# A change to a kernel

A Trainium2 kernel in Tile. Each change is traced through the code before it is run; then its result is given, and at the end why.

## The inputs

From the reference program:

~~~python
D_MODEL = 2048
BATCH = 1
SEQ = 512
DEPTH = 1
GRID_W = 64
CTX_LEN = 256
SSM_WIDTH = D_MODEL // 2
SSM_GROUP = 16
SSM_GROUPS = SSM_WIDTH // SSM_GROUP
SSM_STATE = 64
FFT_WIDTH = D_MODEL - SSM_WIDTH
FFT_GROUPS = 4
FFT_GROUP = FFT_WIDTH // FFT_GROUPS
N_BRANCH = 2
IN_WIDTH = SSM_WIDTH + FFT_WIDTH + N_BRANCH * D_MODEL
D_FF = 4 * D_MODEL
ALPHA = (2 * DEPTH) ** 0.25
BETA = (8 * DEPTH) ** -0.25
LN_EPS = 1e-5
DT_MIN = 1e-3
DT_MAX = 1e-1
POS_BASE = 10000.0
kernel_name = "hybrid_s5_fnet_dit_trunk"
_first_inputs = setup_inputs
_narrow_inputs = setup_inputs
~~~

The reference program's inputs, by name, type and shape:

~~~text
x: float32 [1, 512, 2048]
c: float32 [1, 2048]
ctx: float32 [1, 256, 2048]
c_ctx: float32 [2048]
w_mod: float32 [1, 2048, 12288]
b_mod: float32 [1, 12288]
w_in: float32 [1, 2048, 6144]
lam_re: float32 [1, 2, 64, 64]
lam_im: float32 [1, 2, 64, 64]
log_step: float32 [1, 2, 64]
ssm_b_re: float32 [1, 2, 64, 64, 16]
ssm_b_im: float32 [1, 2, 64, 64, 16]
ssm_c_re: float32 [1, 2, 64, 16, 64]
ssm_c_im: float32 [1, 2, 64, 16, 64]
d_skip: float32 [1, 1024]
w_glu: float32 [1, 1024, 1024]
w_ps: float32 [1, 1024, 2048]
w_pf: float32 [1, 1024, 2048]
w_o: float32 [1, 2048, 2048]
ln1_g: float32 [1, 2048]
ln1_b: float32 [1, 2048]
w_up: float32 [1, 2048, 8192]
w_down: float32 [1, 8192, 2048]
ln2_g: float32 [1, 2048]
ln2_b: float32 [1, 2048]
~~~

## The kernel

This version passes the check below. Parts that the changes do not touch are left out, as marked.

~~~python
import math
import numpy as np
import concourse.bass as bass
import concourse.tile as tile
from concourse import mybir
F32 = mybir.dt.float32
F32R = mybir.dt.float32r
I32 = mybir.dt.int32
AF = mybir.ActivationFunctionType
OP = mybir.AluOpType
D = 2048
T = 512
TC = 256
KT = D // 128
ALPHA = 2.0 ** 0.25
EPS = 1e-5
SL = 8
NJ, NJC = T // SL, TC // SL
NP = NJ + NJC
NDIR = (4, 2, 2, 2, 2, 2, 2, 2)
NF = 5 * NJ
def _consts():
# ... lines 23 to 50 left out
def layout(x, c, ctx, c_ctx, w_mod, b_mod, w_in, lam_re, lam_im, log_step, ssm_b_re, ssm_b_im,
           ssm_c_re, ssm_c_im, d_skip, w_glu, w_ps, w_pf, w_o, ln1_g, ln1_b, w_up, w_down, ln2_g, ln2_b):
    A = lambda v: np.asarray(v)
    C = np.ascontiguousarray
# ... lines 55 to 64 left out
    o["bmodT"] = C(A(b_mod)[0].reshape(96, 128).T)
    wi = A(w_in)[0].reshape(KT, 128, 48, 128)
    o["wf"] = C(wi[:, :, 8:14].reshape(8, 2, 128, 6, 128).transpose(0, 2, 3, 1, 4)).reshape(8, 128, 1536)
    wi = wi.transpose(2, 1, 0, 3).reshape(48, 128, 2048)
    o["wi"] = C(np.concatenate([wi[14:16], wi[0:8], wi[32:48], wi[16:32]], 0))
    def narrow(w):
        n = w.shape[1] // 128
        return C(w.reshape(8, 128, n, 128).transpose(2, 1, 0, 3).reshape(n // 2, 2, 128, 1024)
                 .transpose(0, 2, 1, 3)).reshape(n // 2, 128, 2048)
    o["wglu"] = narrow(A(w_glu)[0])
    o["wps"] = narrow(A(w_ps)[0])
    rows = []
    for g in range(4):
# ... lines 78 to 84 left out
    def par(v):
        s = v.reshape(2, 16, 4, 64).transpose(3, 1, 0, 2).reshape(64, 128)
        p = v.reshape(2, 16, 2, 2, 64).transpose(3, 4, 1, 0, 2).reshape(128, 64)
        return C(np.concatenate([np.concatenate([s, s], 0), p], 1))
    o["lamr"], o["lami"] = par(lr), par(li)
    o["lstp"] = par(np.repeat(ls[:, :, None], 64, 2))
    def bc(a, b):
        v = np.concatenate([a, b], 0)
        return C(v.reshape(128, 2, 16, 4, 16).transpose(2, 0, 1, 3, 4)).reshape(16, 128, 128)
# ... lines 94 to 101 left out
class Stream:
    def __init__(self, nc, raw, hi, lo, nraw, ahead):
        self.nc, self.raw, self.hi, self.lo = nc, raw, hi, lo
        self.nraw, self.ahead = nraw, ahead
        self.units, self.jobs = [], []
        self.loaded, self.njob, self.nload = {}, 0, 0
        self.ready, self.low = [], nc.vector
        self.pins = set()
    def add(self, ap, cuts=None):
        u = len(self.units)
        self.units.append(ap)
        if cuts is None:
            w = ap.shape[1] // 2
            cuts = ((0, w), (w, w))
        for c, w in cuts:
            self.jobs.append((u, c, w))
    def plain(self, ap, f, hold=False):
        self.jobs.append((len(self.units), f, hold))
        self.units.append(ap)
    def load(self):
        u = self.nload
        self.nload += 1
        ap = self.units[u]
        t = self.raw.tile([128, 2048], F32, name="raw", tag="raw")
        w = ap.shape[-1] * (ap.shape[1] if len(ap.shape) == 3 else 1)
        d = t[:, :w]
        self.nc.sync.dma_start(d if len(ap.shape) == 2 else d.rearrange("p (a b) -> p a b", a=ap.shape[1]), ap)
        self.loaded[u] = t
    def fill(self, n=None):
        cur = self.jobs[self.njob][0] if self.njob < len(self.jobs) else len(self.units)
        while self.nload < min([len(self.units)] + [u + (n or self.nraw) for u in {cur} | self.pins]):
            self.load()
    def step(self):
# ... lines 135 to 139 left out
        else:
            r = self.loaded[u][:, c:c + w]
            h = self.hi.tile([128, 1024], F32R, name="whi", tag="whi")
            l = self.lo.tile([128, 1024], F32R, name="wlo", tag="wlo")
# ... lines 144 to 147 left out
    def pump(self):
        self.fill()
        if self.jobs[self.njob][0] in self.loaded and self.njob < len(self.jobs) and callable(self.jobs[self.njob][1]):
            self.step()
    def prepare(self):
        while self.njob < len(self.jobs) and len(self.ready) < 1 + self.ahead:
            c, hold = self.jobs[self.njob][1:]
            if callable(c) and hold:
                break
            self.step()
    def take(self):
        self.prepare()
        return self.ready.pop(0)
class Slots:
    def __init__(self):
        self.now, self.pe, self.post, self.gens = 0, {}, {}, []
    def later(self, k, f, pe=False):
        (self.pe if pe else self.post).setdefault(self.now + k, []).append(f)
    def gen(self, g, rate):
        f = [g, rate, 0.0]
        self.gens.append(f)
        return f
    def run(self, body=None):
        for f in self.pe.pop(self.now, []):
            f()
        if body is not None:
            body()
        while self.now in self.post:
            for f in self.post.pop(self.now):
                f()
        for f in list(self.gens):
            f[2] += f[1]
            while f[2] >= 1:
                f[2] -= 1
                try:
                    next(f[0])
                except StopIteration:
                    self.gens.remove(f)
                    break
        assert self.now not in self.pe and self.now not in self.post
        self.now += 1
    def flush(self, *gens):
        while any(g in self.gens for g in gens) or (not gens and (self.pe or self.post or self.gens)):
            self.run()
        if gens:
            self.settle()
    def settle(self):
        while self.pe or self.post:
            self.run()
def trunk(tc, I, out, dbg=None):
    nc = tc.nc
    V, S, G, P, Q = nc.vector, nc.scalar, nc.gpsimd, nc.tensor, nc.sync
    pools = []
    def pool(name, bufs=1, side="left", **k):
        p = tc.tile_pool(name=name, bufs=bufs, side=side, **k)
        h = p.__enter__()
        pools.append(p)
        return h, p
    def close(p):
        pools.remove(p)
        p.__exit__(None, None, None)
    ms = tc.manual_schedule()
    ms.__enter__()
    def show(name, ap):
        if dbg is not None and name in dbg:
            Q.dma_start(dbg[name], ap)
    const, _ = pool("const")
    rawp, _ = pool("raw", 3)
    hip, _ = pool("hi", 4)
    lop, _ = pool("lo", 4)
    big, _ = pool("big")
    psum, _ = pool("psum", 1, space=bass.MemoryType.PSUM)
    def mmps(name="mm"):
        return psum.tile([128, 512], F32, name=name, tag="mm", bufs=6)
    def axps(name="ax"):
        return psum.tile([128, 512], F32, name=name, tag="ax", bufs=2)
    def small(pl, w, name, bufs=2, dt=F32):
        return pl.tile([128, w], dt, name=name, tag=name, bufs=bufs)
    def const_in(name, shape):
        t = const.tile(shape, F32, name="c_" + name)
        Q.dma_start(t, I[name])
        return t
    raw32 = lambda ap: ap.bitcast(F32)
    def rsqrt(var, n):
        v, t, r = (small(const, 2, m)[:, :n] for m in ("rs_v", "rs_t", "rs_r"))
        V.tensor_scalar(v, var, EPS, None, op0=OP.add)
        V.tensor_scalar(r.bitcast(I32), v.bitcast(I32), -0.5, float(0x5f3759df), op0=OP.mult, op1=OP.add)
        for _ in range(3):
            V.tensor_tensor(t, r, r, OP.mult)
            V.tensor_tensor(t, t, v, OP.mult)
            V.tensor_scalar(t, t, -0.5, 1.5, op0=OP.mult, op1=OP.add)
            V.tensor_tensor(r, r, t, OP.mult)
        return r
    def bstats(z):
        st = const.tile([128, 4, 6], F32, name="bst", tag="bst", bufs=2)
        for k in range(4):
            V.bn_stats(st[:, k], z[:, k * 512:(k + 1) * 512])
        return st
    def moments(*stats):
        n = len(stats)
        mv = const.tile([128, 2, 2], F32, name="bmv", tag="bmv", bufs=2)
        for i, s_ in enumerate(stats):
            V.bn_aggr(mv[:, i], s_.rearrange("p a b -> p (a b)"))
        r = rsqrt(mv[:, :n, 1], n)
        nb = small(const, 2, "bnb")[:, :n]
        V.tensor_tensor(nb, mv[:, :n, 0], r, OP.mult)
        V.tensor_scalar(nb, nb, -1.0, None, op0=OP.mult)
        m = [(r[:, i:i + 1], nb[:, i:i + 1]) for i in range(n)]
        return m if n > 1 else m[0]
    def mm3(ps, a, b, start, stop):
        (ah, al), (bh, bl) = a, b
        P.matmul(ps, ah, bh, start=start, stop=False)
        P.matmul(ps, ah, bl, start=False, stop=False)
        P.matmul(ps, al, bh, start=False, stop=stop)
    def transposes(src, alloc=axps):
        ps = alloc()
        for k in range(4):
            P.transpose(ps[:, k * 128:(k + 1) * 128], src[:, k * 128:(k + 1) * 128], ident)
        return ps
# ... lines 267 to 278 left out
    uT = uf.tile([128, 8, T], F32, name="uT")
    f1 = uf.tile([128, 2, 2, 256], F32, name="f1")
    st, st_p = pool("start")
    xn2 = st.tile([128, 8, T], F32, name="xn2")
    xnT = lambda k: uT[:, k] if k < 8 else xn2[:, k - 8]
    X = big.tile([128, 8, D], F32, name="X", tag="HM")
# ... lines 285 to 297 left out
    one01 = const.tile([128, 3], F32, name="one01")
# ... lines 299 to 301 left out
    modT = const.tile([128, 96], F32, name="modT")
    modC = const.tile([128, 32], F32, name="modC")
    mt = {}
    def mload(i):
        if i < 32:
            mt[i] = st.tile([128, 2048], F32, name="mraw", tag="mraw", bufs=3)
            Q.dma_start(mt[i], I["wmodh"][i // 4, i % 4])
    W = Stream(nc, rawp, hip, lop, 3, 2)
# ... lines 310 to 313 left out
    cc = const.tile([128, KT, 2], F32, name="cc")
# ... lines 315 to 320 left out
    def mstep(acc, w, col, first):
        if first:
            V.tensor_scalar(acc, w, col, None, op0=OP.mult)
        else:
            V.scalar_tensor_tensor(acc, w, col, acc, op0=OP.mult, op1=OP.add)
    class Mod:
        def __init__(self, q):
            self.q, self.ps, self.nd, self.accs = q, None, NDIR[q], []
        def add(self, lhs, rhs, last):
            first = self.ps is None
            if first:
                self.ps = axps("cols")
            P.matmul(self.ps[:2], lhs, rhs, start=first, stop=last)
        def unit(self, r):
# ... lines 335 to 338 left out
            for k in range(4):
# ... lines 340 to 344 left out
                if kt == 0:
                    self.accs = [st.tile([128, 512], F32, name=n, tag=n, bufs=2) for n in ("macl", "macc")]
# ... lines 347 to 349 left out
        def finish(self):
            for i, a in enumerate(self.accs):
                self.add(one01[:, i:i + 2], a, i == 1)
            self.row = st.tile([2, 512], F32, name="mrow", tag="mrow", bufs=1)
            S.activation(self.row, self.ps[:2], AF.Copy)
        def cols(self):
            ps = axps("mcol")
            for j in range(4):
                P.transpose(ps[:, 2 * j:2 * j + 2], self.row[:, j * 128:(j + 1) * 128], ident[:2, :2])
            pv = ps[:, :8].rearrange("p (s k v) -> p s k v", s=2, v=2)
            for i, dst in enumerate((modT, modC)):
                for s_ in range(2):
                    o = 16 * s_ + 2 * self.q
                    V.tensor_tensor(dst[:, o:o + 2], pv[:, s_, :, i], bmodT[:, o:o + 2], OP.add)
    def features(q):
        hs = []
        for k in (2 * q, 2 * q + 1):
            h = st.tile([128, T], F32, name="hr", tag="hr", bufs=2)
            S.activation(h, xnT(k), AF.Identity, scale=modT[:, 16 + k:17 + k], bias=modT[:, k:k + 1])
            S.activation(HM[:, 0, k], h, AF.Copy)
            hs.append(h)
        for k, h in zip((2 * q, 2 * q + 1), hs):
            V.tensor_tensor(HM[:, 1, k], h, HM[:, 0, k], OP.subtract)
    def part(q, i):
        wh, wl = W.take()
        for t in range(3):
            for kk in range(2):
                k = 2 * q + kk
                c = (2 * t + kk) * 128
                mm3(keep[3 * i + t], (wh[:, c:c + 128], wl[:, c:c + 128]), (HM[:, 0, k], HM[:, 1, k]), k == 0, k == KT - 1)
    md = Mod(0)
    pos = {}
    def xpos(tt):
        for c in range(2):
            pos[tt, c] = ps = mmps()
            P.matmul(ps, psel[:64, tt * 128:(tt + 1) * 128], ptab[:64, c * 512:(c + 1) * 512], start=True, stop=True)
# ... lines 386 to 399 left out
    def xturn(tt, both):
        for k4 in range(4):
            ps = transposes(xts[tt][:, k4 * 512:(k4 + 1) * 512], mmps)
            dst = (uT if k4 < 2 else xn2)[:, 4 * (k4 % 2):4 * (k4 % 2) + 4, tt * 128:(tt + 1) * 128]
            if both and k4 % 2:
                V.tensor_copy(dst, ps.rearrange("p (a b) -> p a b", a=4))
            else:
                S.activation(dst, ps.rearrange("p (a b) -> p a b", a=4), AF.Copy)
# ... lines 408 to 410 left out
    md.unit(0)
    xturn(0, False)
    xturn(1, False)
    W.fill(2)
    xstats((2, 3))
# ... lines 416 to 423 left out
    HM = big.tile([128, 2, KT, T], F32R, name="h", tag="HM")
# ... lines 425 to 451 left out
    show("h", raw32(HM[:, 0]))
    sl = Slots()
    later = sl.later
    macc = {}
    def mod_units():
        for c in range(2, 6):
            for s_ in range(4):
                for r in range(4):
                    yield I["wmod"][c - 2, s_, r], lambda raw, u, c=c, s_=s_, r=r: mod_unit(raw, c, s_, r)
    def mod_unit(raw, c, s_, r):
        if r == 0:
            macc[0] = const.tile([128, 512], F32, name="macc", tag="macc", bufs=2)
# ... lines 464 to 468 left out
        def row():
            ps = axps()
            P.transpose(ps[:16, :128], modT[:, 16 * c:16 * c + 16], ident)
            def post():
                t = const.tile([16, 128], F32, name="mrow")
                S.activation(t, ps[:16, :128], AF.Copy)
                Q.dma_start(dM[c // 4], t)
            later(0, post)
        def pe():
            ps = axps()
            for j in range(4):
                P.matmul(ps[:, j:j + 1], acc[:, j * 128:(j + 1) * 128], ones, start=True, stop=True)
            later(0, lambda: V.tensor_tensor(modT[:, o:o + 4], ps[:, :4], bmodT[:, o:o + 4], OP.add))
            if c in (2, 5) and s_ == 3:
                later(2, row, pe=True)
        if r == 3:
            later(3, pe, pe=True)
    mu = mod_units()
    def queue(units, nmod=0):
        done = 0
        for i, (ap, cuts) in enumerate(units):
            W.add(ap, cuts)
            while done < (i + 1) * nmod // len(units):
                W.plain(*next(mu))
                done += 1
    whole = lambda n, us: [(I[n][u], None) for u in us]
    def product(nh, rhs, kts, n=T):
        ps = mmps()
        per = kts // nh
        for h in range(nh):
            wh, wl = W.take()
            def body():
                for k in range(per):
                    kt = h * per + k
                    mm3(ps[:, :n], (wh[:, k * 128:(k + 1) * 128], wl[:, k * 128:(k + 1) * 128]), rhs(kt),
                        kt == 0, kt == kts - 1)
            sl.run(body)
        return ps
    hrhs = lambda k: (HM[:, 0, k], HM[:, 1, k])
    ff, ff_p = pool("fft", side="left")
    CTt = ff.tile([128, 4, NF], F32, name="ctt")
    STt = ff.tile([128, 4, NF], F32, name="stt")
    Q.dma_start(CTt, I["ct"].rearrange("p (a b) -> p a b", a=4))
    Q.dma_start(STt, I["st"].rearrange("p (a b) -> p a b", a=4))
    NQ = ff.tile([128, 4, 128], F32, name="NQ")
    G.memset(NQ, 0.0)
    MIR = slice(255, 63, -1)
    NM = T - NF
    queue(whole("wi", range(2)), 2)
    for m in range(2):
        ps = product(2, hrhs, KT)
        later(0, lambda ps=ps, m=m: S.activation(uT[:, 6 + m], ps, AF.Copy))
    sl.settle()
    def context(tt):
        def f(raw, u):
            W.pins.add(u)
            r, nb = moments(bstats(raw))
            S.activation(raw, raw, AF.Identity, scale=r, bias=nb)
            def pe(k4):
                ps = transposes(raw[:, k4 * 512:(k4 + 1) * 512])
                if k4 == 3:
                    W.pins.remove(u)
                later(0, lambda: S.activation(xcT[:, 4 * k4:4 * k4 + 4, tt * 128:(tt + 1) * 128],
                                              ps.rearrange("p (a b) -> p a b", a=4), AF.Copy))
            for k4 in range(4):
                later(2 + k4 // 2, lambda k4=k4: pe(k4), pe=True)
        return f
    def cfeatures():
        for k in range(KT):
            t = cw.tile([128, TC], F32, name="hcr", tag="hcr", bufs=2)
            V.tensor_scalar(t, xcT[:, k], modC[:, 16 + k:17 + k], modC[:, k:k + 1], op0=OP.mult, op1=OP.add)
            S.activation(hc[:, 0, k], t, AF.Copy)
            V.tensor_tensor(hc[:, 1, k], t, hc[:, 0, k], OP.subtract)
            if k % 2:
                yield
    for _ in range(12):
        W.plain(*next(mu))
    queue(whole("wi", range(2, 4)))
    W.plain(I["ctx"][0:128], context(0))
    queue(whole("wi", range(4, 6)))
    W.plain(I["ctx"][128:256], context(1))
    queue(whole("wi", range(6, 8)))
    queue(whole("wi", range(8, 10)), 2)
    queue(whole("wi", range(2, 10)), 4)
    queue(whole("wi", range(10, 42)), 14)
    queue(whole("wpf", range(1)))
    W.fill()
    def step1(g):
        XY = ff.tile([128, 4, 2, 128], F32, name="XY", tag="XY", bufs=2)
        o = 128 - 32 * g
        for t2 in range(2):
            ps = axps()
            for t in range(2):
                tt = 2 * t2 + t
                for c in range(2):
                    P.matmul(ps[:, t * 256:(t + 1) * 256], uT[:, 2 * g + c, tt * 128:(tt + 1) * 128],
                             f1[:, c, :, o:o + 128], start=c == 0, stop=c == 1)
            pv = ps.rearrange("p (a b c) -> p a b c", a=2, b=2)
            S.activation(XY[:, 2 * t2:2 * t2 + 2], pv, AF.Copy)
            S.activation(NQ[:, 2 * t2:2 * t2 + 2, 32 * g:32 * g + 1], pv[:, :, 1, 32 * g:32 * g + 1], AF.Copy)
        G.memset(XY[:, :, 1, 32 * g:32 * g + 1], 0.0)
        return XY
    def step2(g, XY):
        pa, pb = mmps(), mmps()
        for p_, tab, i in ((pa, CTt, 0), (pb, STt, 1)):
            for tt in range(4):
                P.matmul(p_[:, :NF], XY[:, tt, i, :], tab[:, tt], start=tt == 0, stop=tt == 3)
        def evac():
            At = ff.tile([128, NF], F32, name="At", tag="At", bufs=1)
            S.activation(At, pa[:, :NF], AF.Copy)
            for i, (op, po) in enumerate(((OP.subtract, OP.add), (OP.add, OP.subtract))):
                r = ff.tile([128, T], F32, name="fr", tag="fr", bufs=2)
                V.tensor_tensor(r[:, NM:], At, pb[:, :NF], op)
                V.tensor_tensor(r[:, :NM], At[:, MIR], pb[:, MIR], po)
                Q.dma_start(pfs[2 * g + i], r)
        evac()
    box = {}
    def piece(g):
        nxt = step1(g + 1) if g < 3 else None
        step2(g, box.pop(g))
        box[g + 1] = nxt
    def last():
        pn = mmps()
        for tt in range(4):
            P.matmul(pn[:, :NF], NQ[:, tt], CTt[:, tt], start=tt == 0, stop=tt == 3)
        nqr = ff.tile([128, T], F32, name="nqr", tag="fr", bufs=2)
        S.activation(nqr[:, NM:], pn[:, :NF], AF.Copy)
        S.activation(nqr[:, :NM], pn[:, MIR], AF.Copy)
        for g in range(4):
            Q.dma_start(pfs[2 * g + 1, 32 * g:32 * g + 1], nqr[32 * g:32 * g + 1])
    box[0] = step1(0)
    for g in range(4):
        for _ in range(3):
            W.pump()
        sl.run(lambda: piece(g))
    W.prepare()
    sl.run(last)
    sl.settle()
    close(ff_p)
    close(uf_p)
    cx, cx_p = pool("cx", side="left")
    xcT = cx.tile([128, KT, TC], F32, name="xcT")
    hc = cx.tile([128, 2, KT, TC], F32R, name="hc")
    prmp, prm_p = pool("prm", side="right")
    prm = {n: prmp.tile([128, w], F32, name="f_" + n) for n, w in
           (("cr", 128), ("cis", 128), ("ncr", 128), ("nci", 128), ("r8", 64), ("c8", 64), ("s8", 64))}
    cw, cw_p = pool("cw", side="right")
    pp_ = cw
    def fexp(x, n):
        w = x.shape[1]
        mk = lambda nm, dt=F32: pp_.tile([128, w], dt, name=nm, tag=nm, bufs=1)
        k, r, p, i = mk("e_k"), mk("e_r"), mk("e_p"), mk("e_i", I32)
        o = pp_.tile([128, w], F32, name=n, tag=n, bufs=1)
        V.tensor_scalar(o, x, -110.0, 95.0, op0=OP.max, op1=OP.min)
        V.tensor_scalar(k, o, 1.0 / math.log(2.0), 12582912.0, op0=OP.mult, op1=OP.add)
        V.tensor_scalar(k, k, -12582912.0, None, op0=OP.add)
        V.scalar_tensor_tensor(r, k, -0.693359375, o, op0=OP.mult, op1=OP.add)
        V.scalar_tensor_tensor(r, k, 2.12194440e-4, r, op0=OP.mult, op1=OP.add)
        V.tensor_scalar(p, r, 1.0 / 5040, 1.0 / 720, op0=OP.mult, op1=OP.add)
        V.tensor_tensor(p, p, r, OP.mult)
        for f in (120, 24, 6, 2, 1):
            V.scalar_tensor_tensor(p, p, 1.0 / f, r, op0=OP.add, op1=OP.mult)
        V.tensor_scalar(p, p, 1.0, None, op0=OP.add)
        V.tensor_scalar(r, k, 0.5, 12582912.0, op0=OP.mult, op1=OP.add)
        V.tensor_scalar(r, r, -12582912.0, None, op0=OP.add)
        V.tensor_tensor(k, k, r, OP.subtract)
        V.tensor_scalar(i, r, 127.0, 8388608.0, op0=OP.add, op1=OP.mult)
        V.tensor_tensor(p, p, i.bitcast(F32), OP.mult)
        V.tensor_scalar(i, k, 127.0, 8388608.0, op0=OP.add, op1=OP.mult)
        V.tensor_tensor(o, p, i.bitcast(F32), OP.mult)
        return o
    def cmul(eng, ore, oim, ar, ai, br, bi, t):
        eng.tensor_tensor(ore, ar, br, OP.mult)
        eng.tensor_tensor(t, ai, bi, OP.mult)
        eng.tensor_tensor(ore, ore, t, OP.subtract)
        eng.tensor_tensor(oim, ar, bi, OP.mult)
        eng.tensor_tensor(t, ai, br, OP.mult)
        eng.tensor_tensor(oim, oim, t, OP.add)
    def params():
        mk = lambda nm, w=192, tag=None: pp_.tile([128, w], F32, name=nm, tag=tag or nm, bufs=1)
        lr, li, ls = mk("p_lr"), mk("p_li"), mk("p_ls")
        for t, n in ((lr, "lamr"), (li, "lami"), (ls, "lstp")):
            Q.dma_start(t, I[n])
        pwt = pp_.tile([128, 16, 2, 72], F32, name="pwt")
        yield
        dt = fexp(ls, "p_dt")
        yield
        e = mk("p_e", tag="p_ls")
        V.tensor_tensor(e, lr, dt, OP.mult)
        mag = fexp(e, "p_mag")
        yield
        an, co, si = mk("p_an"), mk("p_co"), mk("p_si")
        V.tensor_tensor(an, li, dt, OP.mult)
        k = mk("p_k", tag="p_dt")
        V.tensor_scalar(k, an, 1.0 / (2 * math.pi), 12582912.0, op0=OP.mult, op1=OP.add)
        V.tensor_scalar(k, k, -12582912.0, None, op0=OP.add)
        for cc in (-6.28125, -1.93500518798828125e-3, -3.019915981956753e-7):
            V.scalar_tensor_tensor(an, k, cc, an, op0=OP.mult, op1=OP.add)
        V.tensor_scalar(an, an, 3.1415925, -3.1415925, op0=OP.min, op1=OP.max)
        S.activation(si, an, AF.Sin)
        S.activation(k, an, AF.Abs)
        V.tensor_scalar(k, k, -1.0, math.pi / 2, op0=OP.mult, op1=OP.add)
        S.activation(co, k, AF.Sin)
        yield
        are, aim = mk("p_are", 128), mk("p_aim", 128)
        V.tensor_tensor(are, mag[:, :128], co[:, :128], OP.mult)
        V.tensor_tensor(aim, mag[:, :128], si[:, :128], OP.mult)
        nr, den, t, ci = (mk(n, 128, tag) for n, tag in
                          (("p_nr", "e_k"), ("p_den", "e_r"), ("p_t", "e_p"), ("p_ci", None)))
        cr = prm["cr"]
        V.tensor_scalar(nr, are, -1.0, None, op0=OP.add)
        V.tensor_tensor(den, lr[:, :128], lr[:, :128], OP.mult)
        V.tensor_tensor(t, li[:, :128], li[:, :128], OP.mult)
# ... lines 682 to 684 left out
        V.tensor_tensor(t, aim, li[:, :128], OP.mult)
        V.tensor_tensor(cr, cr, t, OP.add)
        V.tensor_tensor(cr, cr, den, OP.mult)
        V.tensor_tensor(ci, aim, lr[:, :128], OP.mult)
        V.tensor_tensor(t, nr, li[:, :128], OP.mult)
        V.tensor_tensor(ci, ci, t, OP.subtract)
        V.tensor_tensor(ci, ci, den, OP.mult)
        yield
        cis, ncr, nci = (prm[n] for n in ("cis", "ncr", "nci"))
        V.tensor_scalar(nci, ci, -1.0, None, op0=OP.mult)
        V.tensor_scalar(cis, nci, sgn, None, op0=OP.mult)
        V.tensor_scalar(ncr, cr, sgn, -1.0, op0=OP.mult, op1=OP.mult)
        pr, pi = (pwt[:, :, i].rearrange("p b (x n) -> p b x n", n=9) for i in range(2))
        b3 = lambda t: t.rearrange("p (b x) -> p b x", x=8)
        tp = pp_.tile([128, 16, 8, 4], F32, name="pw_t")
        V.memset(pr[:, :, :, 0], 1.0)
        V.memset(pi[:, :, :, 0], 0.0)
        V.tensor_copy(pr[:, :, :, 1], b3(are))
        V.tensor_copy(pi[:, :, :, 1], b3(aim))
        for n in (1, 2, 4):
            br = pr[:, :, :, n:n + 1].to_broadcast([128, 16, 8, n])
            bi = pi[:, :, :, n:n + 1].to_broadcast([128, 16, 8, n])
            cmul(V, pr[:, :, :, n + 1:2 * n + 1], pi[:, :, :, n + 1:2 * n + 1], pr[:, :, :, 1:n + 1], pi[:, :, :, 1:n + 1],
                 br, bi, tp[:, :, :, :n])
            yield
        for p_ in (pr, pi):
            V.tensor_copy(tp, p_[:, :, :, 5:9])
            V.tensor_copy(p_[:, :, 4:8, 5:9], p_[:, :, 4:8, 3::-1])
            V.tensor_copy(p_[:, :, 4:8, 0:4], tp[:, :, 4:8, ::-1])
        S.dma_start(dPw, pwt)
        yield
        u = mk("p_u", 64)
        r8, c8, s8 = (prm[n] for n in ("r8", "c8", "s8"))
        V.tensor_copy(r8, mag[:, 128:])
        V.tensor_copy(c8, co[:, 128:])
        V.tensor_copy(s8, si[:, 128:])
        for _ in range(3):
            V.tensor_tensor(r8, r8, r8, OP.mult)
            V.tensor_tensor(u, s8, s8, OP.mult)
            V.scalar_tensor_tensor(s8, s8, 2.0, c8, op0=OP.mult, op1=OP.mult)
            V.tensor_tensor(c8, c8, c8, OP.mult)
            V.tensor_tensor(c8, c8, u, OP.subtract)
    fpar = sl.gen(params(), 0.6)
    for m in range(8):
        ps = product(2, hrhs, KT)
        def evac(ps=ps, m=m):
            u = cw.tile([128, T], F32, name="usl", tag="usl", bufs=2)
            S.activation(u, ps, AF.Copy)
            S.dma_start(dUl[m], u)
        later(0, evac)
        if m == 4:
            fcf = sl.gen(cfeatures(), 1.5)
    sl.flush(fcf)
    W.low = G
    for m in range(8):
        ps = product(2, lambda k: (hc[:, 0, k], hc[:, 1, k]), KT, TC)
        def evac(ps=ps, m=m):
            u = cw.tile([128, T], F32, name="usl", tag="usl", bufs=2)
            S.activation(u[:, :TC], ps[:, :TC], AF.Copy)
            S.dma_start(dUc[m], u[:, :TC])
        later(0, evac)
    W.low = V
    sl.flush(fpar)
    close(cw_p)
    close(cx_p)
    ss, ss_p = pool("ssm", side="left")
    sp, sp_p = pool("gates", side="right")
    dsk = ss.tile([16, 64], F32, name="dsk")
    i16 = ss.tile([16, 16], F32, name="i16")
    Q.dma_start(dsk, I["dsk"])
    Q.dma_start(i16, I["i16"])
    def stages(gb, base):
        b, hh = divmod(gb, 2)
        g0 = 4 * gb
        o = {}
        at_ = lambda k, f, pe=False: later(base + k + 3, f, pe)
        def load():
            o["bcs"] = ss.tile([128, 4, 2, 4, 16], F32, name="bcs", tag="bcs", bufs=1)
            Q.dma_start(o["bcs"].rearrange("p a b c d -> p (a b c d)"), I["bc"][gb])
            pk = ss.tile([128, 2, 72], F32, name="pkb", tag="pkb", bufs=3)
            Q.dma_start(pk, dPw[:, gb])
            for i, n in enumerate(("pr", "pi")):
                o[n] = pk[:, i].rearrange("p (d g n) -> p d g n", d=2, n=9)
            for n, t in prm.items():
                w = t.shape[1] // 16
                o[n] = t[:, w * gb:w * (gb + 1)].rearrange("p (d x) -> p d x", d=2)
        def loadu():
            U = o["U"] = ss.tile([128, 4, NP], F32, name="Ut", tag="Ut", bufs=3)
            for dst, src, n in ((U[:, :, :NJ], dUl, NJ), (U[:, :, NJ:], dUc, NJC)):
                Q.dma_start(dst, bass.AP(tensor=src.tensor, offset=src.offset + (b * 128 + 64 * hh) * SL * n,
                                         ap=[[n, 128], [16 * SL * n, 4], [1, n]]))
        def fbt():
            B1, B2, C1, C2 = (o["bcs"][:, i] for i in range(4))
            bt = o["bt"] = ss.tile([128, 2, 2, 4, 16], F32, name="bt", tag="bt", bufs=3)
            x1 = o["x1"] = ss.tile([128, 2, 2, 4, 16], F32, name="x1", tag="x1", bufs=2)
            t = ss.tile([128, 2, 4, 16], F32, name="btt", tag="btt", bufs=1)
            par = lambda n: o[n][:, :, :, None].to_broadcast([128, 2, 4, 16])
            V.tensor_tensor(bt[:, 0], par("cr"), B1, OP.mult)
            V.tensor_tensor(t, par("cis"), B2, OP.mult)
            V.tensor_tensor(bt[:, 0], bt[:, 0], t, OP.add)
            V.tensor_tensor(bt[:, 1], par("ncr"), B2, OP.mult)
            V.tensor_tensor(t, par("nci"), B1, OP.mult)
            V.tensor_tensor(bt[:, 1], bt[:, 1], t, OP.add)
            S.activation(x1[:, 0], C1, AF.Copy, scale=sgn)
            S.activation(x1[:, 1], C2, AF.Copy)
        def wop(e, dst, n, i, d):
            a = o[n][:, d]
            a = a[:, :, 0:SL] if d == 0 else a[:, :, 1:SL + 1]
            e.tensor_tensor(dst.rearrange("p g (c s) -> p g c s", s=SL),
                            a[:, :, None, :].to_broadcast([128, 4, 16, SL]),
                            o["bt"][:, i, d][:, :, :, None].to_broadcast([128, 4, 16, SL]), OP.mult)
        def vop(e, dst, n, i, d):
            e.tensor_tensor(dst.rearrange("p g (n c) -> p g n c", c=16),
                            o[n][:, d][:, :, :, None].to_broadcast([128, 4, 9, 16]),
                            o["x1"][:, i, d][:, :, None, :].to_broadcast([128, 4, 9, 16]), OP.mult)
        def wpool():
            o["wa"] = [ss.tile([128, 4, 128], F32, name="wa", tag="wa", bufs=3) for _ in range(2)]
            for d in range(2):
                wop(G, o["wa"][d], "pr", 0, d)
        def wdve(d):
            t = ss.tile([128, 4, 144], F32, name="tb", tag="tb", bufs=1)
            wop(V, t[:, :, :128], "pi", 1, d)
            V.tensor_tensor(o["wa"][d], o["wa"][d], t[:, :, :128], OP.add)
        def wtr(d):
            ps = axps()
            for g in range(4):
                P.transpose(ps[:, g * 128:(g + 1) * 128], o["wa"][d][:, g], ident)
            if d == 0:
                o["Wt"] = ss.tile([128, 2, 4, 128], F32, name="Wt", tag="Wt", bufs=1)
            later(0, lambda: S.activation(o["Wt"][:, d], ps.rearrange("p (a b) -> p a b", a=4), AF.Copy))
        def vpool():
            o["Vt"] = ss.tile([128, 2, 4, 144], F32, name="Vt", tag="Vt", bufs=3)
            for d in range(2):
                vop(G, o["Vt"][:, d], "pr", 0, d)
        def vdve(d):
            t = ss.tile([128, 4, 144], F32, name="tbv", tag="tb", bufs=1)
            vop(V, t, "pi", 1, d)
            V.tensor_tensor(o["Vt"][:, d], o["Vt"][:, d], t, OP.subtract)
        def pmat(h):
            if h == 0:
                o["Ps"] = ss.tile([16, 4, 240], F32, name="Ps", tag="Ps", bufs=1)
                o["ds"] = ss.tile([16, 4, 16], F32, name="ds", tag="ds", bufs=1)
            Ps, ds = o["Ps"], o["ds"]
            ps = axps()
            for i in range(2):
                g = 2 * h + i
                P.matmul(ps[:16, i * 256:i * 256 + 128], o["bt"][:, 0, 0, g], o["Vt"][:, 0, g, 0:128], start=True, stop=True)
                P.matmul(ps[:16, i * 256 + 128:i * 256 + 256], o["bt"][:, 0, 1, g], o["Vt"][:, 1, g, 16:144], start=True, stop=True)
            pv = ps[:16].rearrange("p (g d n) -> p g d n", g=2, d=2)
            def post():
                gs = slice(2 * h, 2 * h + 2)
                S.activation(Ps[:, gs, 112:240], pv[:, :, 0], AF.Copy)
                S.activation(Ps[:, gs, 0:112], pv[:, :, 1, 0:112], AF.Copy)
                V.tensor_tensor(ds[:, gs], i16[:, None, :].to_broadcast([16, 2, 16]),
                                dsk[:, g0 + 2 * h:g0 + 2 * h + 2, None].to_broadcast([16, 2, 16]), OP.mult)
                V.tensor_tensor(ds[:, gs], ds[:, gs], pv[:, :, 1, 112:128], OP.add)
                V.tensor_tensor(Ps[:, gs, 112:128], Ps[:, gs, 112:128], ds[:, gs], OP.add)
            later(0, post)
        def pstore():
            S.dma_start(dP[gb], o["Ps"].rearrange("p a b -> p (a b)"))
        def tload():
            o["Tt"] = ss.tile([128, 4, 128], F32, name="Tt", tag="Tt", bufs=1)
            for g in range(4):
                Q.dma_start(o["Tt"][:, g], bass.AP(tensor=dP.tensor, offset=dP.offset + gb * 16 * 960 + g * 240,
                                                   ap=[[960, 16], [16, SL], [1, 128]]))
        def etab(part):
            dg = lambda t: t.rearrange("p (d g) n -> p d g n", d=2)
            if part == 0:
                o["Er"] = ss.tile([128, 4, NP], F32, name="Er", tag="Er", bufs=2)
                o["Ei"] = ss.tile([128, 4, NP], F32, name="Ei", tag="Ei", bufs=2)
# ... lines 855 to 859 left out
            Et = ss.tile([128, 4, 32], F32, name="Et", tag="Et", bufs=1)
# ... lines 861 to 868 left out
        def drive(d):
# ... lines 870 to 873 left out
            if d == 0:
                o["re"] = ss.tile([128, 2, 2, NP], F32, name="re", tag="re", bufs=2)
                o["im"] = ss.tile([128, 2, 2, NP], F32, name="im", tag="im", bufs=2)
            def post():
                for i, n in ((0, "re"), (1, "im")):
                    for par in range(2):
                        src = pv[64 * i:64 * i + 64, :, par]
                        dst = o[n][64 * par:64 * par + 64, d]
                        if d == 0:
                            S.activation(dst[:, :, NJC:], src[:, :, :NJ], AF.Copy)
                            S.activation(dst[:, :, :NJC], src[:, :, NJ:], AF.Copy)
                        else:
                            S.activation(dst, src[:, :, ::-1], AF.Copy)
            later(0, post)
        fl = lambda t: t.rearrange("p d g n -> p (d g) n")
        def rot(i):
            re, im = fl(o["re"]), fl(o["im"])
            n = ("vr", "vi")[i]
            v = o[n] = ss.tile([128, 4, NP], F32, name=n, tag=n, bufs=1)
            t = ss.tile([128, 4, NP], F32, name="vt", tag="vt", bufs=1)
            x, y, op = ((re, im, OP.add), (im, re, OP.subtract))[i]
            V.tensor_tensor(v, x, o["Er"], OP.mult)
            V.tensor_tensor(t, y, o["Ei"], OP.mult)
            V.tensor_tensor(v, v, t, op)
        def scan():
            for n, v in (("re", "vr"), ("im", "vi")):
                h = fl(o[n])
                for k in range(4):
                    V.tensor_tensor_scan(h[:, k], o["r8"][:, k // 2, k % 2:k % 2 + 1].to_broadcast([128, NP]),
                                         o[v][:, k], 0.0, OP.mult, OP.add)
        def back(i):
            s_ = slice(NJC - 1, NP - 1)
            hr, hi = fl(o["re"]), fl(o["im"])
            if i == 0:
                o["Hs"] = ss.tile([128, 2, 4, NJ], F32, name="Hs", tag="Hs", bufs=1)
            pa, pb, op = ((hr, hi, OP.subtract), (hi, hr, OP.add))[i]
            v = ss.tile([128, 4, NP], F32, name="bv", tag=("vr", "vi")[i], bufs=1)
            t = ss.tile([128, 4, NP], F32, name="bt_", tag="vt", bufs=1)
            V.tensor_tensor(v[:, :, :NJ], pa[:, :, s_], o["Er"][:, :, s_], OP.mult)
            V.tensor_tensor(t[:, :, :NJ], pb[:, :, s_], o["Ei"][:, :, s_], OP.mult)
            for par in range(2):
                p_ = slice(64 * par, 64 * par + 64)
                for d in range(2):
                    o_ = o["Hs"][64 * i:64 * i + 64, d].rearrange("p (a b) n -> p a b n", b=2)[:, :, par]
                    if d == 1:
                        o_ = o_[:, :, ::-1]
                    V.tensor_tensor(o_, v[p_, 2 * d:2 * d + 2, :NJ], t[p_, 2 * d:2 * d + 2, :NJ], op)
        def readout():
            ps = axps()
            for g in range(4):
                y = ps[:, g * NJ:(g + 1) * NJ]
                P.matmul(y, o["Tt"][:, g], o["U"][:, g, :NJ], start=True, stop=False)
                P.matmul(y, o["Vt"][:, 0, g, 16:144], o["Hs"][:, 0, g], start=False, stop=False)
                P.matmul(y, o["Vt"][:, 1, g, 0:128], o["Hs"][:, 1, g], start=False, stop=True)
            def post():
                Y = ss.tile([128, 4 * NJ], F32, name="Y", tag="Y", bufs=1)
                S.activation(Y, ps[:, :4 * NJ], AF.Copy)
                S.dma_start(bass.AP(tensor=dY.tensor, offset=dY.offset + gb * 4 * 8192, ap=[[NJ, 128], [8192, 4], [1, NJ]]),
                            Y.rearrange("p (g j) -> p g j", g=4))
            later(0, post)
        def yload():
            o["yT"] = ss.tile([128, SL, NJ], F32, name="yT", tag="yT", bufs=1)
            for g in range(8):
                Q.dma_start(o["yT"][16 * g:16 * g + 16],
                            bass.AP(tensor=dY.tensor, offset=dY.offset + (8 * b + g) * 8192,
                                    ap=[[NJ, 16], [16 * NJ, SL], [1, NJ]]))
        def gelu(i):
            y = o["yT"][:, ::-1]
            if i == 0:
                o["yv"] = ss.tile([128, SL, NJ], F32, name="yv", tag="yv", bufs=1)
            v = o["yv"]
            if i == 0:
                S.activation(v, y, AF.Square)
                S.activation(v, v, AF.Copy, scale=0.044715, bias=1.0)
            elif i == 1:
                V.tensor_tensor(v, v, y, OP.mult)
            elif i == 2:
                S.activation(v, v, AF.Tanh, scale=math.sqrt(2.0 / math.pi))
            elif i == 3:
                V.scalar_tensor_tensor(v, v, 1.0, y, op0=OP.add, op1=OP.mult)
            elif i == 4:
                S.activation(v, v, AF.Copy, scale=0.5)
                S.dma_start(dG[b], v.rearrange("p a b -> p (a b)"))
        for k, f, *a in ((-3, load), (0, fbt), (1, wpool), (2, vpool), (2, wdve, 0), (3, wdve, 1),
                         (3, etab, 0), (4, etab, 1), (5, etab, 2), (4, vdve, 0), (5, vdve, 1), (4, loadu),
                         (8, rot, 0), (9, rot, 1), (9, scan), (8, pstore), (9, tload), (10, back, 0), (11, back, 1)):
            at_(k, lambda f=f, a=a: f(*a))
        for k, f, *a in ((4, wtr, 0), (5, wtr, 1), (6, drive, 0), (7, drive, 1), (7, pmat, 0), (7, pmat, 1),
                         (13, readout)):
            at_(k, lambda f=f, a=a: f(*a), pe=True)
        if hh == 1:
            at_(14, yload)
            for i, k in enumerate((16, 17, 17, 18, 18)):
                at_(k, lambda i=i: gelu(i))
    for gb in range(16):
        stages(gb, 15 * gb // 4)
    for m in range(32):
        ps = product(2, hrhs, KT)
        def evac(ps=ps, m=m):
            t = sp.tile([128, 512], F32, name="sg", tag="sp", bufs=2)
            S.activation(t, ps, AF.Sigmoid)
            S.dma_start(sgs[m], t)
        later(0, evac)
    def fparts(i):
        def f(raw, u):
            for k in range(4 * i, 4 * i + 4):
                r = raw[:, (k % 4) * 512:(k % 4 + 1) * 512]
                S.activation(HM[:, 0, k], r, AF.Copy)
                V.tensor_tensor(HM[:, 1, k], r, HM[:, 0, k], OP.subtract)
        return f
    for i in range(2):
        W.plain(pfs[4 * i:4 * i + 4].rearrange("k p t -> p k t"), fparts(i), hold=True)
    queue(whole("wpf", range(1, 8)))
    queue(whole("wglu", range(4)), 4)
    queue(whole("wps", range(8)), 6)
    queue(whole("wo", range(16)), 4)
    queue(whole("wo", range(8, 16)))
    for _ in range(2):
        W.pump()
    def gparts(b):
        t = sp.tile([128, 512], F32, name="gtl", tag="sp", bufs=2)
        Q.dma_start(t, dG[b])
        S.activation(HM[:, 0, 8 + b], t, AF.Copy)
        V.tensor_tensor(HM[:, 1, 8 + b], t, HM[:, 0, 8 + b], OP.subtract)
    for b in range(6):
        later(2 + b, lambda b=b: gparts(b))
    for m in range(16):
        sf = sp.tile([128, 512], F32, name="sfl", tag="pfl", bufs=2)
        Q.dma_start(sf, sgs[m])
        ps = product(1, hrhs, 8)
        def evac(ps=ps, m=m, sf=sf):
            V.tensor_tensor(sf, sf, ps, OP.mult)
            later(0, lambda: S.dma_start(mfs[m], sf))
        later(0, evac)
    sl.settle()
    for b in (6, 7):
        gparts(b)
    close(sp_p)
    close(prm_p)
    close(ss_p)
    gl, gl_p = pool("glu", side="left")
    ys = gl.tile([128, 2, 8, T], F32R, name="ys")
    sp, sp_p = pool("merge", side="right")
    for m in range(8):
        gt = sp.tile([128, 512], F32, name="gt", tag="gt", bufs=2)
        Q.dma_start(gt, dG[m])
        ps = product(1, lambda k: hrhs(8 + k), 8)
        def evac(ps=ps, m=m, gt=gt):
            t = sp.tile([128, 512], F32, name="gs", tag="sgt", bufs=3)
            S.activation(t, ps, AF.Sigmoid)
            V.tensor_tensor(t, t, gt, OP.mult)
            S.activation(ys[:, 0, m], t, AF.Copy)
            V.tensor_tensor(ys[:, 1, m], t, ys[:, 0, m], OP.subtract)
        evac()
    show("ys", raw32(ys[:, 0]))
    for m in range(16):
        sgt = sp.tile([128, 512], F32, name="sgt", tag="sgt", bufs=3)
        mft = sp.tile([128, 512], F32, name="mft", tag="mft", bufs=3)
        Q.dma_start(sgt, sgs[16 + m])
        Q.dma_start(mft, mfs[m])
        ps = product(1, lambda k: (ys[:, 0, k], ys[:, 1, k]), 8)
        def evac(ps=ps, m=m, sgt=sgt, mft=mft):
            V.tensor_tensor(sgt, sgt, ps, OP.mult)
            V.tensor_tensor(sgt, sgt, mft, OP.add)
            S.activation(HM[:, 0, m], sgt, AF.Copy)
            V.tensor_tensor(HM[:, 1, m], sgt, HM[:, 0, m], OP.subtract)
        if m < 15:
            later(0, evac)
        else:
            evac()
    sl.settle()
    close(sp_p)
    close(gl_p)
    show("mg", raw32(HM[:, 0]))
    zp, zp_p = pool("z", side="left")
    Z = zp.tile([128, 4, D], F32, name="Z")
    stt = zp.tile([128, 4, 4, 6], F32, name="stt")
    lnp, lnp_p = pool("ln", side="right")
    wo, wo_p = pool("wo", side="right")
    m2 = wo.tile([128, D], F32, name="m2")
    Q.dma_start(m2, dM[0:1].rearrange("o a b -> o (a b)").to_broadcast([128, D]))
    def wo_block(cb, tts):
        cs = slice(cb * 512, (cb + 1) * 512)
        pss = {tt: mmps() for tt in tts}
        xp = {}
        def fetch(tt):
            x = xp[tt] = wo.tile([128, 512], F32, name="xr", tag="xr", bufs=4)
            Q.dma_start(x, I["x"][tt * 128:(tt + 1) * 128, cs])
            t = wo.tile([128, 512], F32, name="pos", tag="pos", bufs=2)
            Q.dma_start(t, I["posr"][:, cs] if cb < 2 else
                        I["posc"][tt * 128:(tt + 1) * 128, cb * 512 - 1024:cb * 512 - 512])
            G.tensor_tensor(x, x, t, OP.add)
        for hf in range(8):
# ... lines 1067 to 1069 left out
            def body():
                for tt in tts:
                    ts = slice(tt * 128, (tt + 1) * 128)
                    for k in range(2):
                        kt = 2 * hf + k
                        mm3(pss[tt], (HM[:, 0, kt, ts], HM[:, 1, kt, ts]),
                            (wh[:, k * 512:(k + 1) * 512], wl[:, k * 512:(k + 1) * 512]), kt == 0, kt == KT - 1)
            sl.run(body)
        def evac(tt):
            V.tensor_tensor(Z[:, tt, cs], pss[tt], m2[:, cs], OP.mult)
            V.scalar_tensor_tensor(Z[:, tt, cs], xp[tt], ALPHA, Z[:, tt, cs], op0=OP.mult, op1=OP.add)
            V.bn_stats(stt[:, tt, cb], Z[:, tt, cs])
        for i, tt in enumerate(tts):
            later(i // 2, lambda tt=tt: evac(tt))
    def norms(tts):
        st2 = {}
        quad = lambda c: slice(c * 512, (c + 1) * 512)
        for tt in tts:
# ... lines 1088 to 1091 left out
            st2[tt] = const.tile([128, 4, 6], F32, name="bst", tag="bst", bufs=2)
            yield
        for c in range(4):
            gb = []
            for n in ("g1", "b1"):
                t = lnp.tile([128, 512], F32, name="gb", tag="gb", bufs=3)
                Q.dma_start(t, I[n][:, quad(c)].to_broadcast([128, 512]))
                gb.append(t)
            for tt in tts:
                z = Z[:, tt, quad(c)]
                V.tensor_tensor(z, z, gb[0], OP.mult)
                G.tensor_tensor(z, z, gb[1], OP.add)
            yield
            for tt in tts:
                V.bn_stats(st2[tt][:, c], Z[:, tt, quad(c)])
        for tt in tts:
# ... lines 1108 to 1110 left out
            for k4 in range(4):
                n2 = lnp.tile([128, 512], F32, name="n2", tag="n2", bufs=2)
                S.activation(n2, z[:, k4 * 512:(k4 + 1) * 512], AF.Identity, scale=r, bias=nb)
                def pe(k4=k4, n2=n2, ts=ts):
                    ps = transposes(n2)
                    def post():
                        hr = lnp.tile([128, 4, 128], F32, name="hr2", tag="hr2", bufs=1)
                        for k in range(4):
                            kt = 4 * k4 + k
                            V.tensor_scalar(hr[:, k], ps[:, k * 128:(k + 1) * 128], modT[:, 64 + kt:65 + kt],
                                            modT[:, 48 + kt:49 + kt], op0=OP.mult, op1=OP.add)
                        S.activation(HM[:, 0, 4 * k4:4 * k4 + 4, ts], hr, AF.Copy)
                        V.tensor_tensor(HM[:, 1, 4 * k4:4 * k4 + 4, ts], hr, HM[:, 0, 4 * k4:4 * k4 + 4, ts], OP.subtract)
                    later(0, post)
                later(1, pe, pe=True)
                yield
            Q.dma_start(dX[tt], z)
    for b in range(8):
        queue(whole("wup", range(8 * b, 8 * b + 8)), 2 if 0 < b < 5 else 0)
        if b == 0:
            queue(whole("wup", range(8)))
        if b < 7:
            queue(whole("wdn", range(8 * b, 8 * b + 8)), 2 if 0 < b < 5 else 0)
        else:
            queue(whole("wdn", range(56, 64)))
            queue([(I["wdn"][56 + u], None if u % 2 == 0 else ((0, 1024),)) for u in range(8)])
            queue([(I["wdn"][56 + u][:, 1024:], ((0, 1024),)) for u in range(1, 8, 2)])
    for cb in range(2):
        wo_block(cb, range(4))
    for cb in (2, 3):
        wo_block(cb, (0, 1))
    fa = sl.gen(norms((0, 1)), 1.0)
    for cb in (2, 3):
        wo_block(cb, (2, 3))
    sl.flush(fa)
    close(wo_p)
    ml, ml_p = pool("mlp", side="left")
    at = {}
    def up(m, t0, t1):
        n = t1 - t0
        ps = product(2, lambda k: (HM[:, 0, k, t0:t1], HM[:, 1, k, t0:t1]), KT, n)
        def evac():
            if t0 == 0:
                at[m] = (ml.tile([128, T], F32R, name="ah", tag="ah", bufs=8),
                         ml.tile([128, T], F32R, name="al", tag="al", bufs=8))
            ah, al = at[m]
            r = ml.tile([128, T], F32, name="rl", tag="rl", bufs=2)
            S.activation(r[:, :n], ps[:, :n], AF.Relu)
            V.tensor_tensor(r[:, :n], r[:, :n], r[:, :n], OP.mult)
            S.activation(ah[:, t0:t1], r[:, :n], AF.Copy)
            V.tensor_tensor(al[:, t0:t1], r[:, :n], ah[:, t0:t1], OP.subtract)
        return evac
    def down(tts, hfs, pss):
        for hf in hfs:
            wh, wl = W.take()
            def body():
                for tt in tts:
                    ts = slice(tt * 128, (tt + 1) * 128)
                    for k in range(2):
                        kt = 2 * hf + k
                        mm3(pss[tt], (at[kt][0][:, ts], at[kt][1][:, ts]),
                            (wh[:, k * 512:(k + 1) * 512], wl[:, k * 512:(k + 1) * 512]),
                            hf == hfs[0] and k == 0, hf == hfs[-1] and k == 1)
            sl.run(body)
    fb = sl.gen(norms((2, 3)), 1.0)
    for m in range(8):
        ev = up(m, 0, 256)
        later(0, ev)
    sl.flush(fb)
    close(lnp_p)
    show("h2", raw32(HM[:, 0]))
# ... lines 1182 to 1184 left out
    def plus(ps, tt, cb, first):
        z = Z[:, tt, cb * 512:(cb + 1) * 512]
        if first:
            S.activation(z, ps, AF.Copy)
        else:
            V.tensor_tensor(z, z, ps, OP.add)
    m5p, m5p_p = pool("m5", side="right")
    m5 = m5p.tile([128, D], F32, name="m5")
    def residual():
        for cb in range(4):
            cs = slice(cb * 512, (cb + 1) * 512)
            for tt in range(4):
                x1 = m5p.tile([128, 512], F32, name="x1", tag="x1", bufs=1)
                Q.dma_start(x1, dX[tt, :, cs])
                yield
                V.tensor_tensor(Z[:, tt, cs], Z[:, tt, cs], m5[:, cs], OP.mult)
                V.scalar_tensor_tensor(Z[:, tt, cs], x1, ALPHA, Z[:, tt, cs], op0=OP.mult, op1=OP.add)
        yield
# ... lines 1203 to 1215 left out
    for m in range(8):
        ev = up(m, 0, T)
        later(0, ev) if m < 7 else ev()
        if m == 0:
            fr = sl.gen(residual(), 1.5)
    sl.flush(fr)
    F = big.tile([128, 8, D], F32, name="F", tag="HM")
    Q.dma_start(F[:, 0], I["g2"].to_broadcast([128, D]))
    Q.dma_start(F[:, 1], I["b2"].to_broadcast([128, D]))
    def accum(ps, tt, cb, stats):
        cs = slice(cb * 512, (cb + 1) * 512)
        t = ml.tile([128, 512], F32, name="dt", tag="rl", bufs=2)
        V.tensor_tensor(t, ps, m5[:, cs], OP.mult)
        V.tensor_tensor(Z[:, tt, cs], Z[:, tt, cs], t, OP.add)
        if stats:
            V.bn_stats(stt[:, tt, cb], Z[:, tt, cs])
    def final(tt, w):
        r, nb = moments(stt[:, tt])
        for c in range(0, D, w):
            z = Z[:, tt, c:c + w]
            S.activation(z, z, AF.Identity, scale=r, bias=nb)
            V.tensor_tensor(z, z, F[:, 0, c:c + w], OP.mult)
            (G if c * 2 < D else V).tensor_tensor(z, z, F[:, 1, c:c + w], OP.add)
            Q.dma_start(out[tt * 128:(tt + 1) * 128, c:c + w], z)
            yield
# ... lines 1241 to 1245 left out
    def finals():
        yield
        for tt in (0, 1):
            yield from final(tt, 1024)
    ff_ = sl.gen(finals(), 0.5)
    for cb in range(4):
        pss = {tt: mmps() for tt in (2, 3)}
        down((2, 3), range(3), pss)
        for tt in (2, 3):
            later(tt - 2, lambda ps=pss[tt], tt=tt, cb=cb: accum(ps, tt, cb, False))
    sl.flush(ff_)
    ws = [W.take() for _ in range(4)]
    for tt in (2, 3):
# ... lines 1259 to 1266 left out
        for _ in final(tt, 512):
# ... lines 1268 to 1271 left out
def kernel(**inputs):
    import concourse.bacc as _bacc
    from concourse.bass_utils import run_bass_kernel_spmd as _run
    nc = _bacc.Bacc("TRN2", target_bir_lowering=False, num_devices=1)
    arrays = {"in_" + n: a for n, a in layout(**inputs).items()}
    aps = {n[3:]: nc.dram_tensor(n, a.shape, mybir.dt.from_np(a.dtype), kind="ExternalInput").ap()
           for n, a in arrays.items()}
    out = nc.dram_tensor("out", (T, D), F32, kind="ExternalOutput").ap()
# ... lines 1280 to 1285 left out
~~~

## The check

Each version is built for the chip and then run in the instruction-level simulator with its race detector on. The run must end, and the outputs must be finite and agree with the reference within bounds. A version can fail by a data race, a semaphore race, a deadlock, NaN or inf, wrong values, a read of memory that it has not written, or a refusal by the build. The simulator fills memory that was never written with NaN and refuses most reads of bytes that still belong to an earlier tile. Tile gives a tile its slot at its first write; tiles of one tag take their slots in the order in which the code first writes them, while other ready work may be reordered; a deadlock over slots is found when the kernel is built.

## Change 1, to the kernel above

~~~diff
--- before.py
+++ after.py
@@ -541,7 +541,7 @@
             V.tensor_tensor(hc[:, 1, k], t, hc[:, 0, k], OP.subtract)
             if k % 2:
                 yield
-    for _ in range(12):
+    for _ in range(8):
         W.plain(*next(mu))
     queue(whole("wi", range(2, 4)))
     W.plain(I["ctx"][0:128], context(0))
@@ -550,7 +550,7 @@
     queue(whole("wi", range(6, 8)))
     queue(whole("wi", range(8, 10)), 2)
     queue(whole("wi", range(2, 10)), 4)
-    queue(whole("wi", range(10, 42)), 14)
+    queue(whole("wi", range(10, 42)), 16)
     queue(whole("wpf", range(1)))
     W.fill()
     def step1(g):
@@ -598,12 +598,11 @@
             Q.dma_start(pfs[2 * g + 1, 32 * g:32 * g + 1], nqr[32 * g:32 * g + 1])
     box[0] = step1(0)
     for g in range(4):
-        for _ in range(3):
+        for _ in range(2):
             W.pump()
         sl.run(lambda: piece(g))
     W.prepare()
     sl.run(last)
-    sl.settle()
     close(ff_p)
     close(uf_p)
     cx, cx_p = pool("cx", side="left")
@@ -757,7 +756,7 @@
         b, hh = divmod(gb, 2)
         g0 = 4 * gb
         o = {}
-        at_ = lambda k, f, pe=False: later(base + k + 3, f, pe)
+        at_ = lambda k, f, pe=False: later(max(base + k + 1, 0), f, pe)
         def load():
             o["bcs"] = ss.tile([128, 4, 2, 4, 16], F32, name="bcs", tag="bcs", bufs=1)
             Q.dma_start(o["bcs"].rearrange("p a b c d -> p (a b c d)"), I["bc"][gb])
@@ -966,7 +965,7 @@
             for i, k in enumerate((16, 17, 17, 18, 18)):
                 at_(k, lambda i=i: gelu(i))
     for gb in range(16):
-        stages(gb, 15 * gb // 4)
+        stages(gb, 4 * gb)
     for m in range(32):
         ps = product(2, hrhs, KT)
         def evac(ps=ps, m=m):
@@ -985,7 +984,7 @@
         W.plain(pfs[4 * i:4 * i + 4].rearrange("k p t -> p k t"), fparts(i), hold=True)
     queue(whole("wpf", range(1, 8)))
     queue(whole("wglu", range(4)), 4)
-    queue(whole("wps", range(8)), 6)
+    queue(whole("wps", range(8)), 8)
     queue(whole("wo", range(16)), 4)
     queue(whole("wo", range(8, 16)))
     for _ in range(2):
~~~

### Trace

1. The hunks in order.
 - Plain modulation units queued before `wi` 2..4: 12 becomes 8 (tags `raw`, `macc`; `modT` columns).
 - Units spread over `wi` 10..42: 14 becomes 16.
 - Pumps per FFT piece: 3 becomes 2. The `sl.settle()` before `close(ff_p)` goes.
 - `at_`: offset 3 becomes 1, clamped at 0. This moves ssm stages (`ss` tags, PSUM tag `ax`, DRAM `dP`, `dY`, `dG`).
 - Stage base: `15 * gb // 4` becomes `4 * gb`.
 - Units over `wps`: 6 becomes 8.

2. Does the generator run dry, or leave units unused? `mod_units` yields 4·4·4 = 64. Before: 2+12+2+4+14 = 34, then +4+6+4 = 48, then +16 in `wup`/`wdn` = 64. After: 2+8+2+4+16 = 32, then +4+8+4 = 48, then +16 = 64. The totals at the end of `wps` (44) and of `wo` (48) are the same, so the units for the columns 48..79 that `norms` reads are all queued by the end of `wo`, as before, and the `c == 5` units keep their place.

3. Pumps. Four pieces times two is 8 calls to `pump`, and 8 callables are queued, so `W.prepare()` next meets `wi[2]`. Number the units from 0: units 0 and 1 were stepped in the first two products, and the pumps do 2,3 / 4,5 / 6,7 / 8,9. With N the slot of piece 0, unit 3 (`r == 3`) puts `pe` at N+3, and unit 7, stepped at N+2, puts it at N+5. Pieces take N..N+3 and `last` takes N+4. So when the settle is gone, one `pe` is pending.

4. Does that pending closure touch a closed pool? It reads `acc`, made by `const.tile(... name="macc", tag="macc", bufs=2)`, plus `ones`, `bmodT`, `modT` and an `axps` tile. The printed allocations are in `const` and `psum`; some assignments of `mod_unit` are left out. `step1(0)` is called directly, and the other `step1` calls, `step2`, its `evac()` and `last` run inside the body, none through `later`, so every access to `ff` and `uf` is emitted before `close(ff_p)` and `close(uf_p)`. The `uT` evacuations of `wi` 0..1 were settled earlier. The pending `pe` then runs in the first `usl` product at N+5, so the assertion in `run` is met.

5. Does `macc` with two slots form a cycle? Unit 8 first writes the third accumulator, pumped at slot N+3 just before `run` emits the matmuls that read the first. The V write waits for those matmuls. They need accumulator writes earlier on V and an `ax` slot freed by S copies of `step1(3)`, neither behind the waiting V instruction. The earlier code wrote that third tile one slot sooner (N+2), so this is looser. Unit 12 needs the second accumulator, read at N+5; it is queued among the second pass of `wi` 2..10, emitted much later.

6. Context. Jobs after the plains are `wi2, wi3, ctx0, wi4, wi5, ctx1, wi6...`, unchanged. With R = N+5, `ctx1` is stepped before run R+6; its `pe` calls fall at R+8 and R+9, the two runs of product m=4. `cfeatures` begins after that product. Every copy into `xcT` precedes its read, and the pin is removed at R+9.

7. Row for `c == 2`. Unit 15 now sits after the last `wi` of the context pass, stepped at the first take of m=7 there. Its `pe` is three slots on and `row` two more; `sl.flush(fpar)` ends with `settle()`, which loops while `pe` or `post` is nonempty, so `row` is emitted there. `dM[0]` is read much later, into `m2`. Order holds.

8. Stage clamp. Stage `k` of `gb` lands at max(4gb+k+1, 0). For gb=0 `load` goes to slot 0 and `fbt` to 1; for gb=1, `load` is at 2 and `fbt` at 5; for gb=15, 58 and 61. Does gb=1's `load` overwrite the one-slot `bcs` early? gb=0's `fbt` at slot 1 is its printed reader, ahead of slot 2. Generally `load` at 4gb−2 follows the previous `fbt` at 4gb−3. Only gb=0 loses latency between load and use, and the semaphores Tile inserts cover that.

9. Lifetimes with spacing 4 (formerly 3 or 4, so never shorter).
 - `Tt`, one slot: the next `tload` is in the post phase of slot 4gb+14, while this `readout` is in the pe phase of the same slot, earlier.
 - `Vt`, three: reuse at 4gb+15, last read 4gb+14.
 - `U`, three: reuse 4gb+17.
 - `wa`, three for two per gb: reuse 4gb+7, last `wtr` 4gb+6.
 - `Hs`, one: next `back(0)` 4gb+15, read 4gb+14.
 - `Er`/`Ei`, two: gb+2's `etab(0)` and gb's `back(1)` both at 4gb+12; the list holds the older gb first. Parts of `etab` and `drive` are left out, but their distances only grow.
 - `yT`/`yv`, one, every 8 slots: 4gb+15 to 4gb+19 for odd gb.

10. PSUM tag `ax`, two slots. By slot modulo 4: `wtr(0)` 1, `wtr(1)` and `readout` 2, `drive(0)` 3, `drive(1)` and both `pmat` 0. The crowded slot 0 was already one slot before. The third first write waits on an evacuation that depends only on the first tile's matmul; stage work ahead of it on S and V depends on earlier slots. Do the extra modulation units crowd it? Unit 16 is stepped at M+2, then one every 4 runs, so unit 19 is at M+14 and its `pe` at M+17, then M+33, M+49, M+65: all 1 modulo 4, beside `wtr(0)` only. Clear. The Trainium skill's PSUM page makes two engines on one bank and quadrant a collision; each `ax` tile fills a bank, and Tile orders its accesses.

11. Tail. Runs are 64 in the `sg` loop and 16 in the `wpf` loop: M..M+79. `gelu(4)` for b is at 8b+23: 23 for b=0, 63 for b=5, 71 and 79 for b=6, 7. `gparts(b)` for b<6 runs at M+66+b, so b=5 reads at M+71 after the store at M+63. b=6 and b=7 are called after `sl.settle()`, and slot 79 is the last run anyway. The store/load dependency spans queues; the Trainium skill's DMA page orders a dependent DMA by the completion semaphore, which Tile must supply, as it does for every such scratch tensor here. Code order is right everywhere.

12. Overwriting HM. The last spread unit still follows `wi41` (32·16//32 = 16 against 15 before it), so at the last take `prepare` holds `wi41b, wpf0a, wpf0b` and stops there. The next two jobs are the held `fparts`, taken by the two pumps after the `sg` products. No product over the old `hrhs` is left by then.

13. `wps` units. One per unit, two runs each: an accumulator lives about 6+3 runs, its slot is wanted 16 runs after its start. The last one's `pe` is drained by the `sl.settle()` before `close(sp_p)` and touches neither `sp` nor `gl`. No tile size changes.

14. Weighing: no fault was found. The riskiest new access is the unit-7 `pe` that now outlives `close(ff_p)`; its `macc` comes from `const.tile`, which closes it. Second is `dG[5]`, stored at M+63 and read at M+71. The left-out lines of `etab` and `drive` keep some doubt, but their spacing widens. The forecast is a pass.

Verdict before the run: it passes the check (chance of passing: 90 in 100).

### Result

The version passed the check.

## Why change 1 passed

A near version read memory that it had not written, or went out of bounds:

~~~text
RuntimeError: Attempt to read data for sbuf tensor modT_118 (id: 16) accessed memory that's uninitialized
~~~

From that version to this one:

~~~diff
--- before.py
+++ after.py
@@ -985,5 +985,5 @@
     queue(whole("wpf", range(1, 8)))
     queue(whole("wglu", range(4)), 4)
-    queue(whole("wps", range(8)), 6)
+    queue(whole("wps", range(8)), 8)
     queue(whole("wo", range(16)), 4)
     queue(whole("wo", range(8, 16)))
~~~

The riskiest place is the budget of modulation units, because `norms` reads `modT[:, 64 + kt:65 + kt]` up to column 79. `mod_units` yields 16 units per value of `c`, so 48 units cover `c` = 2, 3 and 4, that is, columns 32 to 79 at 16 per `c`, as `row` shows. `mod_unit` is partly left out.

Here 2+8+2+4+16 = 32 units are queued before `wglu`, then 4+8+4 more, 48 in all, by the end of `queue(whole("wo", range(16)), 4)`. The line that keeps this right is `queue(whole("wps", range(8)), 8)`. The 48th unit follows the last `wo` unit of the first pass and is stepped at the seventh take of the first `cb` = 3 block, the one over `(0, 1)`. Call that run K. Its `pe` falls at K+3, while the first `modT` read of `norms((0, 1))` falls at K+9.

The near version differs only in `6`, so it has 46 by then. Its next two units wait for the `wup` queue of `b` = 1, after the norms. Columns 76 to 79 (likely; the offset `o` is left out) are then still unwritten, which fits the message naming `modT_118`. Its total is 62 of 64, so the `c == 5` row would not be stored either; the run stopped before that. The rule comes from the message: in the simulator a read of unwritten bytes such as this one fails.

On a chip. No chip run of this version is shown, and a pass in the simulator leaves that open.

The trace in hindsight. The forecast was right. Step 2 decided it: "The totals at the end of `wps` (44) and of `wo` (48) are the same". It counted totals only; the K+3 write against the K+9 read was left unshown.

Step 9 is false on `wa`: "reuse at 4gb+7, last `wtr` 4gb+6". With three slots and two tiles per `gb`, the first tile's slot is rewritten by the next `gb`'s `wpool` at 4gb+6, after `wtr(0)` at 4gb+5. The second tile's is rewritten at 4gb+10, after `wtr(1)` at 4gb+6. Both stay safe.

Step 11's "slot 79 is the last run anyway" is short by one: the last `evac` is set at M+80, so `sl.settle()` makes one more run; nothing rests on it. The other counts recompute. Steps 4 and 9 rested in part on `mod_unit`, `etab` and `drive`, left out. The pass settles the doubts about the pending `pe` and `dG[5]` for the simulator only.

To carry over. When a change moves units of one generator between queues, add up the units queued before each reader as well as the grand total, and check that the last unit a reader needs is emitted before its first read.
